# A change to a kernel

A Trainium2 kernel in raw Bass. Each change is traced through the code before it is run; then its result is given, and at the end why.

## The inputs

From the reference program:

~~~python
D_MODEL = 1024
BATCH = 1
SEQ = 256
DEPTH = 2
N_A_LAYERS = DEPTH // 2
N_B_LAYERS = DEPTH - N_A_LAYERS
EPS = 1e-6
PLE_DIM = 256
D_FF = ((8 * D_MODEL // 3 + 255) // 256) * 256
A_KEY_DIM = 128
A_HEADS = D_MODEL // A_KEY_DIM
A_VAL_DIM = D_MODEL // A_HEADS
A_WIDTH = A_HEADS * A_KEY_DIM
A_CHUNK = 64
B_HEADS = 16
B_NOPE = 128
B_ROPE = 64
B_VDIM = 128
B_Q_LORA = 512
B_KV_LORA = 256
Q_BLOCK = 128
ROPE_THETA = 10000.0
HEAD_DIM = 64
MOBA_HEADS = D_MODEL // (2 * HEAD_DIM)
NSA_HEADS = D_MODEL // (2 * HEAD_DIM)
NSA_KV_GROUPS = 2
NSA_HPG = NSA_HEADS // NSA_KV_GROUPS
MOBA_BLOCK = 256
MOBA_TOPK = 3
CMP_LEN = 32
CMP_STRIDE = 16
SLC_BLOCK = 64
SLC_TOPN = 16
WINDOW = 512
Q_CHUNK = 128
RMS_EPS = 1e-6
NEG = -1e9
FORCE_BONUS = 1e4
MOBA_W = MOBA_HEADS * HEAD_DIM
NSA_W = NSA_HEADS * HEAD_DIM
KV_W = NSA_KV_GROUPS * HEAD_DIM
SPLITS = [MOBA_W] * 4 + [NSA_W] + [KV_W] * 6 + [3 * NSA_HEADS] + [NSA_W]
D_IN = sum(SPLITS)
_drawn_inputs = setup_inputs
def setup_inputs(seed=0):
    out = dict(first_inputs(seed))
    for name, value in second_inputs(seed + 1).items():
        if name != "x":
            out[name + "_2"] = value
    return out
def setup_inputs(seed=0):
    import zlib
    import numpy as np
    out = dict(_drawn_inputs(seed))
    spreads = {}
    factors = {'a_out_gain': 4.461,
     'kv_norm_in': 8.0,
     'kv_latent_norm': 8.0,
     'b_q_norm': 8.0,
     'b_ada_2': 2.849,
     'pe_k_2': 8.0}
    for name, (base, spread) in spreads.items():
        noise = np.random.default_rng([zlib.crc32(name.encode()), seed]).standard_normal(out[name].shape)
        drawn = base * np.exp(spread * noise) if base else spread * noise
        out[name] = __import__('jax').numpy.asarray(drawn.astype(out[name].dtype))
    for name, factor in factors.items():
        out[name] = (out[name] * factor).astype(out[name].dtype)
    return out
~~~

## The kernel

This version passes the check below. Parts that the changes do not touch are left out, as marked.

~~~python
import numpy as np
import concourse.bass as bass
from concourse import mybir
F32 = mybir.dt.float32
F32R = mybir.dt.float32r
BF16 = mybir.dt.bfloat16
I32 = mybir.dt.int32
U32 = mybir.dt.uint32
ACT = mybir.ActivationFunctionType
ALU = mybir.AluOpType
AX = mybir.AxisListType
P = 128
T = 256
TB = T // P
D = 1024
KD = D // P
FF = 2816
# ... lines 18 to 22 left out
HC = CH // 2
NRAW = 2
# ... lines 25 to 27 left out
MOD = 2 * 3 * D // 4 // 256
# ... lines 29 to 31 left out
NOPE, ROPE, VDIM = 128, 64, 128
SCALE_B = float((NOPE + ROPE) ** -0.5)
HEADS_C = 8
DH = 64
GROUPS = 2
CMP_T = 15
# ... lines 38 to 71 left out
        self.at, self.count, self.last = at, {}, None
# ... lines 73 to 75 left out
        self.last = (sem, n)
# ... lines 77 to 81 left out
        self.last = (sem, self.count[sem.name])
# ... lines 83 to 85 left out
    for f, after in ((0, [("hgrn", 16), ("aout", 4)]), (1, [("ple0", 5), ("kvd", 2)]),
                     (2, [("dq", 2), ("kvup", 4), ("uq", 8), ("bout", 8)]), (3, [("ple1", 5)])):
# ... lines 88 to 94 left out
def build(nc, io, known):
# ... lines 96 to 113 left out
    hi_ready, lo_ready, pe_groups = sem["hi_ready"], sem["lo_ready"], sem["pe_groups"]
    act_steps, dve_steps, pool_steps = sem["act_steps"], sem["dve_steps"], sem["pool_steps"]
    gate_scaled, up_scaled, silu_ready = sem["gate_scaled"], sem["up_scaled"], sem["silu_ready"]
    hidden_ready, hidden_hi, hidden_lo = sem["hidden_ready"], sem["hidden_hi"], sem["hidden_lo"]
    def when(name):
        s, n = known[name] if known else ("pe_groups", 1)
        return sem[s], n
# ... lines 121 to 129 left out
    X = fixed("X", [P, KD, T])
# ... lines 131 to 136 left out
    ident_bf = fixed("ident_bf", [P, P], BF16)
# ... lines 138 to 162 left out
        def place(name, shape, dt=F32):
            size = int(np.prod(shape[1:])) * 4
            t = nc.alloc_sbuf_tensor_at(name, shape, dt, offset=pos[0])
            pos[0] += (size + 63) // 64 * 64
            assert pos[0] <= nc.sbuf_usable_end, (name, pos[0])
            return t
        return place, pos
    place, _ = at_offset(region)
    xtok = place("xtok", [P, TB, D])
    vrow0 = place("vrow0", [P, P])
    place, _ = at_offset(latent_at)
# ... lines 174 to 180 left out
    place, _ = at_offset(region)
# ... lines 182 to 189 left out
    place, _ = at_offset(region)
# ... lines 191 to 194 left out
    hg_v = place("hg_v", [P, TB, D])
# ... lines 196 to 201 left out
    place, _ = at_offset(region + KD * T * 4)
    hg_oh = place("hg_oh", [P, KD, T], F32R)
    place, _ = at_offset(region + 3 * KD * T * 4)
    hg_ol = place("hg_ol", [P, KD, T], F32R)
    place, _ = at_offset(region + 2 * KF * T * 4)
# ... lines 207 to 209 left out
    place, _ = at_offset(region)
# ... lines 211 to 213 left out
    place, _ = at_offset(sq_at + 2 * T * 4)
# ... lines 215 to 218 left out
    place, posn = at_offset(region)
# ... lines 220 to 224 left out
    vb = place("vb", [P, TB, HEADS_B * VDIM])
# ... lines 226 to 229 left out
    place, _ = at_offset(sq_at)
# ... lines 231 to 234 left out
    place, _ = at_offset(oh_at)
    oh = place("oh", [P, HEADS_B, T], F32R)
    place, _ = at_offset(ol_at)
    ol = place("ol", [P, HEADS_B, T], F32R)
    place, _ = at_offset(temp_at)
    sB = place("sB", [P, 3, 2, 3 * P])
    nmB = place("nmB", [P, 3, 4])
    denB = place("denB", [P, 3, 4])
    rdB = place("rdB", [P, 3, 4])
    place, _ = at_offset(sq_at)
    ptB = place("ptB", [P, 2, 2, 3 * P])
# ... lines 246 to 258 stand in the diff
    vcz = place("vcz", [16, GROUPS, 2, P])
    gates = place("gates", [P, TB, 24])
    cbias = place("cbias", [P, HEADS_C, TB, CMP_T], BF16)
    gh = place("gh", [DH, 64])
    gx = place("gx", [DH, 64])
    wc2 = place("wc2", [DH, 3, DH])
    temp_at = posn[0]
    kA = place("kA", [P, 4, T])
    win = place("win", [P, 2, 16, 2 * CMP_T])
    wc1 = place("wc1", [P, 2, 16, DH])
    place, _ = at_offset(temp_at)
    sC = place("sC", [P, 3, 2, 3 * P])
    ptC = place("ptC", [P, 2, 2, 3 * P])
# ... lines 272 to 275 left out
    place, _ = at_offset(latent_at)
    kc2 = place("kc2", [P, 2, GROUPS, T])
    place, _ = at_offset(y_at)
    y2 = place("y2", [P, KD, T])
    place, _ = at_offset(sq_at)
    bias = place("bias", [P, HEADS_C, T], BF16)
    place, _ = at_offset(sq_at + HEADS_C * T * 2)
# ... lines 283 to 289 stand in the diff
    def g_kv(k):
        return col0[:, 81 + k:82 + k]
    def g_latent(k):
        return col0[:, 89 + k:90 + k]
    def g_q(k):
        return col0[:, 91 + k:92 + k]
    def g_final(k):
# ... lines 297 to 309 left out
    def half_columns(c, h):
        return slice(HC * h, HC * h + (used[c][h] or 8)) if c in used else slice(HC * h, HC * (h + 1))
    def slot(w, c, k):
        rows, cols = k
        return w[:, c % NSLOT, 0:rows * cols].rearrange("p (k n) -> p k n", k=rows)
    WIN = ([("qm", j) for j in range(2)] + [("km", j) for j in range(2)] + [("vm", j) for j in range(2)]
           + [("zm", j) for j in range(2)] + [("qn", j) for j in range(2)]
           + [("kcvc", 0), ("kskw", 0), ("vsvw", 0), ("gl", 0)] + [("zn", j) for j in range(2)])
    ITEMS = [("moba", m, True, True) for m in range(4)]
    for m in range(4):
        ITEMS += [("win", m, True, False), ("slc", m, False, False), ("cmp", m, False, True)]
# ... lines 321 to 323 left out
    def _(sp):
# ... lines 325 to 327 left out
        def load(c, k, src):
            r, n = k
            if c in used:
                half_free(c, 1)
                dst = w_raw[:, c % NRAW, 0:r * n].rearrange("p (k n) -> p k n", k=r)
                sp.dma_start(dst, src.rearrange("(k p) n -> p k n", p=P)).then_inc(landed[c % NRAW][0], 16)
                return
            for h in range(2):
                load_half(c, h, r, src[r // 2 * P * h:r // 2 * P * (h + 1), :])
        def load_half(c, h, r, src, i2=0):
            half_free(c, h, i2)
            sp.dma_start(w_raw[:, c % NRAW, HC * h:HC * (h + 1)].rearrange("p (k n) -> p k n", k=r // 2),
                         src.rearrange("(k p) n -> p k n", p=P)).then_inc(landed[c % NRAW][h], 16)
        def load_ffn(f):
# ... lines 342 to 344 left out
            def pair(c, p, it):
                for part in range(2):
                    cols = bass.ds(part * FF + 256 * p + (0 if it is None else 256 * it), 256)
                    for h in range(2):
                        load_half(c + part, h, KD, w_in[D // 2 * h:D // 2 * (h + 1), cols], 0 if it is None else 4 * it)
# ... lines 350 to 358 left out
        def load_cols(name, w, width, cols, count=None):
            c = first[name]
            for j in range(count if count is not None else cols // width):
                load(c + j, (w.shape[0] // P, width), w[:, j * width:(j + 1) * width])
# ... lines 363 to 390 left out
        for u in range(8):
            c = first["uq"] + u
            half_free(c, 1)
            for at_, width in ((0, NOPE), (NOPE, ROPE)):
                for h in range(2):
                    src = io["b_w_uq"][0][:, (2 * u + h) * (NOPE + ROPE) + at_:(2 * u + h) * (NOPE + ROPE) + at_ + width]
                    col = 2 * at_ + h * width
                    sp.dma_start(w_raw[:, c % NRAW, 0:4 * 384].rearrange("p (k n) -> p k n", k=4)[:, :, col:col + width],
                                 src.rearrange("(k p) n -> p k n", p=P)).then_inc(landed[c % NRAW][0], 16)
# ... lines 400 to 402 left out
        for l in range(2):
            w = io["w_in_2"][l]
            for n, (name, j) in enumerate(WIN):
                if name in ("kskw", "vsvw"):
                    c = first[f"win{l}"] + n
                    for h in range(2):
                        half_free(c, h)
                        for i in range(2):
                            off = OFF[name[2 * i:2 * i + 2]]
                            dst = w_raw[:, c % NRAW, HC * h:HC * (h + 1)].rearrange("p (k n) -> p k n", n=256)[:, :, P * i:P * (i + 1)]
                            sp.dma_start(dst, w[D // 2 * h:D // 2 * (h + 1), off:off + P].rearrange("(k p) n -> p k n", p=P)).then_inc(landed[c % NRAW][h], 16)
                    continue
                width = 24 if name == "gl" else 256
# ... lines 416 to 422 left out
    def _(pool):
        did = Steps(at)
# ... lines 425 to 427 left out
        def modulation(f):
# ... lines 429 to 433 left out
            for j in range(MOD):
                acc = mod_acc[:, j, :]
                n = MOD_STEPS * (MOD * f + j)
                for half in range(2):
                    if n:
                        pool.wait_ge(steps, n)
                    cols = slice(256 * (MOD * (f % 2) + j), 256 * (MOD * (f % 2) + j + 1))
                    pool.dma_start(mod_raw[:, :, :], io["w_ada_2"][l][512 * half:512 * half + 512, cols].rearrange("(k p) n -> p k n", p=P)).then_inc(landed_, 16)
# ... lines 442 to 454 left out
        def levels():
# ... lines 456 to 459 left out
            for n, L in enumerate(LEVELS):
                for half, hs in enumerate((slice(0, 4), slice(4, 8))):
# ... lines 462 to 471 left out
            for half, hs in enumerate((slice(0, 4), slice(4, 8))):
# ... lines 473 to 501 left out
        for m in range(4):
            pool.wait_ge(*when(("sq", 9, m)))
            gain = col0[:, 95 + 2 * m:97 + 2 * m].unsqueeze(2).to_broadcast([P, 2, T])
            G.tensor_tensor(X[:, 2 * m:2 * m + 2, :], X[:, 2 * m:2 * m + 2, :], gain, ALU.mult).then_inc(*did(pool_steps, ("x_gain", m)))
        pool.wait_ge(*when(("rs", 8)))
        for m in (2, 3):
            pool.wait_ge(*when(("x_gain", m)))
            G.tensor_tensor(X[:, 2 * m:2 * m + 2, :], X[:, 2 * m:2 * m + 2, :], rep(rs[:, :], 2), ALU.mult).then_inc(*did(pool_steps, ("x", 9, m)))
# ... lines 510 to 516 stand in the diff
                pool.dma_start(wc1[:, kv, :, :], io[f"w_{name}1_2"][l].rearrange("(r p) e -> p r e", p=P)).then_inc(sem["cmp_landed"], 16)
                for n in ((0, 1), (2,))[kv]:
                    pool.dma_start(wc2[:, n, :], io[f"w_{name}2_2"][l]).then_inc(sem["cmp_landed"], 16)
            pool.wait_ge(*when(("rs", 10 + 2 * l)))
            for j in (2, 3):
                G.tensor_tensor(y2[:, 2 * j:2 * j + 2, :], y2[:, 2 * j:2 * j + 2, :], rep(rs[:, :], 2), ALU.mult).then_inc(*did(pool_steps, ("y2_scaled", l, j)))
    @block.scalar
    def _(act):
        did = Steps(at)
# ... lines 526 to 529 left out
        def load_others():
            for dst, src in others:
                act.dma_start(dst, src).then_inc(sem["others_landed"], 16)
# ... lines 533 to 536 left out
        def hi(c, it=None, halves=(0, 1)):
            if c >= n_chunks:
                return
            i2 = 0 if it is None else 32 * it
            i4 = 0 if it is None else 4 * it
            for h in halves:
# ... lines 543 to 545 left out
                cols = half_columns(c, h)
                A(w_hi[:, c % NSLOT, cols], w_raw[:, c % NRAW, cols], ACT.Copy).then_inc(*did(hi_ready))
        def norm(nu, v, gain, s, free, late=()):
            if free is not None:
# ... lines 550 to 552 left out
            for m in range(4):
                act.wait_ge(*when(("x", v, m)))
                for k in (2 * m, 2 * m + 1):
                    A(xh[:, k, :], X[:, k, :], ACT.Copy, scale=gain(k)).then_inc(*did(act_steps, ("xh", nu, k)))
            if free is None:
                hi(1)
            if s is not None:
                if s > 0:
                    act.wait_ge(*when(("sums", s - 1)))
                for m in range(4):
                    A(sq[:, 2 * m:2 * m + 2, :], X[:, 2 * m:2 * m + 2, :], ACT.Square).then_inc(*did(act_steps, ("sq", s, m)))
            for c in late:
                hi(c)
        def root(s):
# ... lines 567 to 569 left out
            A(std[:, :], bank[sums_bank(s)][:, 0:T], ACT.Sqrt, bias=eps[:, :], scale=1.0 / D).then_inc(*did(act_steps, ("std", s)))
        def ffn(f, nu, v, gain, s, free, late=(), aside=None, before_out=None, summed=False):
# ... lines 572 to 574 left out
            def pair(c, p, it=None):
                o = 0 if it is None else 2 * it
                hi(c + AHEAD, it)
                act.wait_ge(gate_scaled, n0 + p + 2 + o)
                if it is not None or p >= 2:
# ... lines 580 to 583 left out
                k = bass.ds(2 * p + (0 if it is None else 4 * it), 2)
                A(hh[:, k, :], hid_t[:, p % 2, :, :], ACT.Copy).then_inc(*did(hidden_hi))
            def first_pair():
                hi(c + AHEAD)
                hi(c + 1 + AHEAD)
                if s is not None:
# ... lines 590 to 641 left out
        for h in range(HEADS_A):
            A(hg_a[:, h, :], hg_a[:, h, :], ACT.Ln, bias=lb[:, h:h + 1], scale=oml[:, h:h + 1]).then_inc(*did(act_steps, ("ln", h)))
# ... lines 644 to 663 left out
        for m in range(4):
            act.wait_ge(*when(("osum", m)))
            A(hg_a[:, 2 * m:2 * m + 2, :], two(bank[m][:, :]), ACT.Ln, bias=eps[:, :], scale=1.0 / P).then_inc(*did(act_steps, ("oln", m)))
# ... lines 667 to 694 left out
        def last_squares(m):
            pair_ = slice(2 * m, 2 * m + 2)
            act.wait_ge(*when(("x", 8, m)))
            A(sq[:, pair_, :], X[:, pair_, :], ACT.Square).then_inc(*did(act_steps, ("sq", 8, m)))
            for k in (2 * m, 2 * m + 1):
                A(sq_f[:, k, :], X[:, k, :], ACT.Square, scale=g_final(k)).then_inc(*did(act_steps, ("sq", 9, m)))
# ... lines 701 to 707 left out
        def latent_split():
            act.wait_ge(*when("cksum"))
            A(std[:, :], bank[2][:, 0:T], ACT.Sqrt, bias=eps[:, :], scale=1.0 / 256).then_inc(*did(act_steps, "ckstd"))
# ... lines 711 to 722 left out
        for u in range(4):
            hi(first["kvup"] + u + AHEAD)
            for b in range(TB):
                act.wait_ge(*when(("v", u, b)))
                A(vb[:, b, 512 * u:512 * u + 512], bank[4 * (u % 2) + 2 + b][:, :], ACT.Copy).then_inc(*did(act_steps, ("vb", u, b)))
            if u == 0:
                act.wait_ge(*when("cqsum"))
                A(std2[:, :], bank[4][:, 0:T], ACT.Sqrt, bias=eps[:, :], scale=1.0 / 512).then_inc(*did(act_steps, "cqstd"))
# ... lines 731 to 735 left out
            hi(first["uq"] + u + AHEAD)
        def exps(item, b0, s, nm, den, width=None):
            act.wait_ge(*when(("max", item)))
            i = item[-1]
            if i >= 3:
                act.wait_ge(*when(("pt", item[:-1] + (i - 3,))))
# ... lines 742 to 748 stand in the diff
                    A(s[:, h, cols], src, ACT.Exp, bias=nm[:, 2 * t + h:2 * t + h + 1],
                      accum_out=den[:, 2 * t + h:2 * t + h + 1]).then_inc(*did(act_steps, ("exps", item)))
        def probs_t(item, buf, width):
            act.wait_ge(*when(("pt", item)))
            for h in range(2):
                A(buf[:, h, 0:width], bank[4 + h][:, 0:width], ACT.Copy).then_inc(*did(act_steps, ("ptcopy", item)))
        for i in range(8):
            exps(("b", i), 2 * (i % 2), sB[:, i % 3], nmB[:, i % 3], denB[:, i % 3])
# ... lines 757 to 771 left out
        def squares(v, s):
            for m in range(4):
# ... lines 774 to 776 left out
                A(sq[:, 2 * m:2 * m + 2, :], X[:, 2 * m:2 * m + 2, :], ACT.Square).then_inc(*did(act_steps, ("sq", s, m)))
# ... lines 778 to 781 left out
        A(std[:, :], std[:, :], ACT.Sqrt, bias=eps[:, :], scale=1.0 / D).then_inc(*did(act_steps, ("std", 9)))
        for l in range(2):
# ... lines 784 to 787 left out
            for k in range(KD):
                act.wait_ge(*when(("xn", l, k)))
                A(xh[:, k, :], sq[:, k, :], ACT.Identity, bias=mods[:, l, k:k + 1]).then_inc(*did(act_steps, ("xh", nu, k)))
            c0 = first[f"win{l}"]
            if l:
                hi(c0 + 2)
            for n, (name, j) in enumerate(WIN):
# ... lines 795 to 799 left out
                if name in ("zm", "zn"):
                    act.wait_ge(*when(("win", l, n)))
                    z = zm if name == "zm" else zn
                    A(z[:, 2 * j:2 * j + 2, :], two(bank[n % 8][:, :]), ACT.Silu).then_inc(*did(act_steps, ("z", l, n)))
                if name == "gl":
                    act.wait_ge(*when(("win", l, n)))
                    A(gates_f[:, :], bank[n % 8][0:24, 0:T], ACT.Sigmoid).then_inc(*did(act_steps, ("gates_f", l)))
            act.wait_ge(*when(("hid", l)))
            A(gh[:, 0:60], bank[0][0:DH, 0:60], ACT.Gelu_apprx_tanh).then_inc(*did(act_steps, ("gelu", l)))
            def tail(i):
                kind, m, start, stop = ITEMS[i]
                probs_t(("c", l, i), ptC[:, i % 2], 2 * P if kind == "cmp" else 3 * P)
            def y_hi(i):
                kind, m, start, stop = ITEMS[i]
                if stop:
                    k = m if kind == "moba" else 4 + m
                    act.wait_ge(*when(("y", l, k)))
                    A(xh[:, k, :], yC[:, k % 2, :], ACT.Copy).then_inc(*did(act_steps, ("yh", l, k)))
            for i, (kind, m, start, stop) in enumerate(ITEMS):
                exps(("c", l, i), 2 * (i % 2), sC[:, i % 3], nmC[:, i % 3], denC[:, i % 3], CMP_T if kind == "cmp" else None)
# ... lines 820 to 838 left out
    def _(pe):
        did = Steps(at)
        mm = nc.tensor.matmul
        release = {}
        def take(b):
            if b in release:
                pe.wait_ge(*when(release[b]))
# ... lines 846 to 853 left out
        def split(c, k, cols=None):
# ... lines 855 to 882 left out
        def columns(c, b, xs, waits, name, tiles=2, kd=KD, width=256):
# ... lines 884 to 886 left out
            if waits is not None:
# ... lines 888 to 895 left out
        def tokens(c, b, xs, name, cols, kd=KD, width=256):
# ... lines 897 to 916 left out
        def ffn(f, nu, s, aside=None, before_out=None):
# ... lines 918 to 921 left out
            def half(c, b, waits, it=None):
                pe.wait_ge(lo_ready, 2 * (c + 1) + (0 if it is None else 8 * it))
# ... lines 924 to 958 left out
            def rows(c, q, it=None, only=None):
                pe.wait_ge(lo_ready, 2 * (c + 1) + (0 if it is None else 8 * it))
                pe.wait_ge(hidden_lo, n0 + q + 1 + (0 if it is None else 4 * it))
# ... lines 962 to 994 left out
        nc.tensor.transpose(bank[4][:, 0:103], vrow0[0:103, :], ident[0:103, 0:103]).then_inc(*did(pe_groups, ("cols", 0)))
        release[4] = ("col", 0)
        pe.wait_ge(*when("memsets"))
        def aside():
            pe.wait_ge(sem["others_landed"], 16 * 3)
            for n, (rows_, cnt) in ((1, (vrow1, 88)), (2, (vrow2, 64))):
                nc.tensor.transpose(bank[4 + n][:, 0:cnt], rows_[0:cnt, :], ident[0:cnt, 0:cnt]).then_inc(*did(pe_groups, ("cols", n)))
                release[4 + n] = ("col", n)
        def positions():
            take(7)
            pe.wait_ge(*when("pos_f"))
            mm(bank[7][:, 0:T], ones[0:1, :], turns[0:1, :], start=True, stop=True).then_inc(*did(pe_groups, "pos"))
# ... lines 1007 to 1023 left out
        release[3] = "rst_copy"
# ... lines 1025 to 1034 left out
        def level(n):
            L, f = LEVELS[n], hg_f[n % 2]
            for m in range(2):
# ... lines 1038 to 1040 left out
                for i in range(8):
                    h, t = 4 * m + i // 2, i % 2
                    keys = f[:, h, t * P:(t + 1) * P]
# ... lines 1044 to 1076 left out
        for m in range(4):
            take(m)
            pe.wait_ge(*when(("osq", m)))
            mm(bank[m][:, :], ones[:, :], sq[:, 2 * m:2 * m + 2, :].rearrange("p a n -> p (a n)"), start=True, stop=True).then_inc(*did(pe_groups, ("osum", m)))
            release[m] = ("oln", m)
        columns(c0 + 15, 0, xs, None, ("pg", 3))
        release[0] = ("g", 3)
# ... lines 1084 to 1119 left out
        release[4] = "ck"
# ... lines 1121 to 1126 left out
        release[5] = "kr"
        sums(4)
        def latent_sums():
# ... lines 1130 to 1137 left out
            mm(bank[3][:, 0:T], const[:, C_PERM:C_PERM + P], kr[:, :], start=True, stop=True).then_inc(*did(pe_groups, "krswap"))
# ... lines 1139 to 1147 left out
        for u in range(4):
# ... lines 1149 to 1151 left out
            b0 = 4 * (u % 2)
# ... lines 1153 to 1175 left out
        def swap(u):
# ... lines 1177 to 1179 left out
            mm(bank[b][:, 0:T], const[:, C_PERM:C_PERM + P], qraw[:, u % 2, :], start=True, stop=True).then_inc(*did(pe_groups, ("qswap", u)))
            release[b] = ("q_sin", u)
        for u in range(8):
# ... lines 1183 to 1185 left out
            b0 = 2 * (u % 2)
# ... lines 1187 to 1203 left out
        def transposes(item, p):
            for h in range(2):
                take(4 + h)
            pe.wait_ge(*when(("probs", item)))
# ... lines 1208 to 1211 left out
            last.then_inc(*did(pe_groups, ("pt", item)))
        def scores_b(i):
            pe.wait_ge(*when(("qr", i)))
            b0 = 2 * (i % 2)
# ... lines 1216 to 1278 left out
        release[sums_bank(9)] = "mean_f"
        for l in range(2):
# ... lines 1281 to 1283 left out
            c0 = first[f"win{l}"]
            for n, (name, j) in enumerate(WIN):
                c, b = c0 + n, n % 8
                key = ("win", l, n)
                if name in ("qm", "km", "qn", "zm", "zn"):
                    columns(c, b, xs, xwait(nu) if n == 0 else None, key)
                    release[b] = ("z", l, n) if name[0] == "z" else ("proj", l, n)
                elif name in ("vm", "vsvw"):
                    tokens(c, b, xs, key, slice(0, 256))
                    release[b] = ("proj", l, n)
                elif name == "gl":
# ... lines 1295 to 1299 left out
                    last.then_inc(*did(pe_groups, key))
                    at[("chunk", c)] = at[key]
                    release[b] = ("gates_f", l)
                elif name in ("kcvc", "kskw"):
                    columns(c, b, xs, None, key)
                    release[b] = ("proj", l, n)
                if n == 14:
                    take(5)
                    for t in range(TB):
# ... lines 1309 to 1311 left out
                if name in ("kskw", "gl"):
# ... lines 1313 to 1315 left out
                    mm(bank[half_][:, :], const[:, C_SWAP:C_SWAP + P], kA[:, 2 * half_:2 * half_ + 2, :].rearrange("p a n -> p (a n)"),
                       start=True, stop=True).then_inc(*did(pe_groups, ("kB", l, half_)))
                    release[half_] = ("kB_used", l, half_)
            take(0)
            pe.wait_ge(sem["cmp_landed"], 80 * (l + 1))
            for kv in range(2):
                pe.wait_ge(*when(("windows", l, kv)))
                for r in range(16):
                    last = mm(bank[0][0:DH, 30 * kv:30 * kv + 30], wc1[:, kv, r, :], win[:, kv, r, :], start=(r == 0), stop=(r == 15))
# ... lines 1325 to 1328 left out
            mm(bank[1][:, 0:30], wc2[:, 0:2, :].rearrange("p a n -> p (a n)"), gh[:, 0:30], start=True, stop=True).then_inc(*did(pe_groups, ("kcmp", l)))
            release[1] = ("kcz", l)
            take(2)
            for g in range(GROUPS):
                last = mm(bank[2][0:CMP_T, g * DH:(g + 1) * DH], gh[:, 30 + 15 * g:45 + 15 * g], wc2[:, 2, :], start=True, stop=True)
            last.then_inc(*did(pe_groups, ("vcmp", l)))
            release[2] = ("vcz", l)
            def scores_c(i):
                kind, m, _, _ = ITEMS[i]
                g = m // 2
                q = qm if kind == "moba" else qs
                b0 = 2 * (i % 2)
                if i == 0:
                    pe.wait_ge(*when(("attn", l)))
                    pe.wait_ge(*when(("z", l, 15)))
                if kind == "cmp":
                    take(b0)
                    for t in range(TB):
                        last = mm(bank[b0][:, t * 2 * CMP_T:(t + 1) * 2 * CMP_T], q[:, m, t * P:(t + 1) * P], kcz[:, g, :, 0:CMP_T], start=True, stop=False)
                        last = mm(bank[b0][:, t * 2 * CMP_T:(t + 1) * 2 * CMP_T], ident_bf[:, :], cbias[:, 2 * m:2 * m + 2, t, :], start=False, stop=True)
# ... lines 1349 to 1361 stand in the diff
                for h in range(2):
                    take(4 + h)
                pe.wait_ge(*when(("probs", ("c", l, i))))
                for h in range(2):
                    for t in range(TB):
                        last = nc.tensor.transpose(bank[4 + h][0:16, t * P:(t + 1) * P], sC[:, i % 3, h, 16 * t:16 * t + 16], ident)
                    release[4 + h] = ("ptcopy", ("c", l, i))
                last.then_inc(*did(pe_groups, ("pt", ("c", l, i))))
            def values_c(i):
                kind, m, start, stop = ITEMS[i]
                g = m // 2
                k = m if kind == "moba" else 4 + m
                b = 6 + k % 2
                pe.wait_ge(*when(("ptcopy", ("c", l, i))))
                if start:
                    take(b)
                o = bank[b][:, 0:T]
# ... lines 1379 to 1391 stand in the diff
            def wout(k):
                pe.wait_ge(*when(("yl", l, k)))
                for j in range(4):
                    c = first[f"wout{l}"] + j
                    if k == 0:
                        take(j)
# ... lines 1398 to 1427 left out
        for m in range(4):
            take(m)
            pe.wait_ge(*when(("x", 11, m)))
            for t in range(TB):
                for k in (2 * m, 2 * m + 1):
                    last = nc.tensor.transpose(bank[m][:, t * T + k % 2 * P:t * T + k % 2 * P + P], X[:, k, t * P:(t + 1) * P], ident)
            last.then_inc(*did(pe_groups, ("xout", m)))
    @block.vector
    def _(dve):
        did = Steps(at)
        V = nc.vector
        def lo(c, it=None, halves=(0, 1)):
            if c >= n_chunks:
                return
            for h in halves:
                dve.wait_ge(hi_ready, 2 * c + h + 1 + (0 if it is None else 8 * it))
                cols = half_columns(c, h)
                V.tensor_tensor(w_lo[:, c % NSLOT, cols], w_raw[:, c % NRAW, cols], f32(w_hi[:, c % NSLOT, cols]), ALU.subtract).then_inc(*did(lo_ready))
        def norm(nu, gain, late=()):
            for k in range(KD):
                dve.wait_ge(*when(("xh", nu, k)))
                V.scalar_tensor_tensor(xl[:, k, :], X[:, k, :], gain(k), f32(xh[:, k, :]), ALU.mult, ALU.subtract).then_inc(*did(dve_steps, ("xl", nu, k)))
# ... lines 1450 to 1456 left out
        def modulation(f):
            dve.wait_ge(*when(("modsum", f)))
            n = slice(2 * MOD * f, 2 * MOD * (f + 1))
            V.tensor_tensor(mods[:, :, :].rearrange("p l n -> p (l n)")[:, n], bank[2][:, 0:2 * MOD], col1[:, n], ALU.add).then_inc(*did(dve_steps, ("mod", f)))
        def ffn(f, nu, v, gain, s, late=(), aside=None, before_out=None):
# ... lines 1462 to 1467 left out
            def pair(c, p, it=None):
                o = 0 if it is None else 2 * it
                o4 = 0 if it is None else 4 * it
# ... lines 1471 to 1516 left out
            for m in range(4):
                dve.wait_ge(*when(("ffn_out", f, m)))
                V.scalar_tensor_tensor(X[:, 2 * m:2 * m + 2, :], two(bank[4 + m][:, :]), 0.5, X[:, 2 * m:2 * m + 2, :], ALU.mult, ALU.add).then_inc(*did(dve_steps, ("x", v + 1, m)))
        for m in range(4):
# ... lines 1521 to 1523 left out
            V.tensor_copy(X[:, 2 * m:2 * m + 2, :], two(bank[m][:, :])).then_inc(*did(dve_steps, ("x", 0, m)))
        V.memset(small[:, 50:51], 0.0).then_inc(*did(gate_scaled))
        V.memset(small[:, 51:52], 0.0).then_inc(*did(up_scaled))
        dve.wait_ge(*when(("cols", 0)))
        V.tensor_copy(col0[:, 0:103], bank[4][:, 0:103]).then_inc(*did(dve_steps, ("col", 0)))
        def aside():
            dve.wait_ge(sem["others_landed"], 16 * 3)
            V.tensor_copy(turns[0:1, :], pos_i[0:1, :]).then_inc(*did(dve_steps, "pos_f"))
            V.tensor_copy(ident_bf[:, :], ident).then_inc(*did(dve_steps))
            for n, (col, cnt) in ((1, (col1, 88)), (2, (col2, 64))):
                dve.wait_ge(*when(("cols", n)))
# ... lines 1535 to 1546 left out
        def angles():
# ... lines 1548 to 1558 left out
            src = ang
            for part in (part1, part2, part3):
                dve.wait_ge(*did.last)
                V.scalar_tensor_tensor(red[:, :], turns[:, :], -part, src[:, :], ALU.mult, ALU.add).then_inc(*did(dve_steps))
                src = red
# ... lines 1564 to 1667 left out
        def add_x(v, name, b0):
            for j in range(4):
# ... lines 1670 to 1672 left out
                V.tensor_tensor(X[:, 2 * j:2 * j + 2, :], X[:, 2 * j:2 * j + 2, :], two(bank[b0 + j][:, :]), ALU.add).then_inc(*did(dve_steps, ("x", v, j)))
# ... lines 1674 to 1681 left out
        def ple(l, nu, v, s):
# ... lines 1683 to 1687 left out
            def finish(j):
# ... lines 1689 to 1692 left out
                V.tensor_tensor(X[:, pair_, :], X[:, pair_, :], pg[:, pair_, :], ALU.add).then_inc(*did(dve_steps, ("x", v + 1, j)))
# ... lines 1694 to 1715 left out
        def latent_split():
# ... lines 1717 to 1724 left out
            for h in range(2):
                rows_ = slice(h * ROPE, (h + 1) * ROPE)
                V.tensor_tensor(krz[rows_, h, :], kr_t[rows_, 0, :], kr_t[rows_, 1, :], ALU.add).then_inc(*did(dve_steps))
# ... lines 1728 to 1773 left out
        def maxima(item, b0, nm):
            for t in range(TB):
                dve.wait_ge(*when(("s", item, t)))
                V.tensor_reduce(nm[:, 2 * t:2 * t + 2], two(bank[b0 + t][:, 0:2 * (t + 1) * P]), AX.X, ALU.max, negate=True).then_inc(*did(dve_steps, ("max", item)))
        def maxima_b(i):
            maxima(("b", i), 2 * (i % 2), nmB[:, i % 3])
        def weigh(item, s, den, rd, gate=None, valid=False, width=None):
            dve.wait_ge(*when(("exps", item)))
# ... lines 1782 to 1786 left out
            if gate is not None:
# ... lines 1788 to 1790 left out
            for h in range(2):
                for t in range(TB):
                    cols = (slice(0, P) if t == 0 else slice(P, 3 * P)) if width is None else slice(16 * t, 16 * t + width)
                    V.tensor_scalar(s[:, h, cols], s[:, h, cols], rd[:, 2 * t + h:2 * t + h + 1], None, ALU.mult).then_inc(*did(dve_steps, ("probs", item)))
# ... lines 1795 to 1811 left out
        for m in range(4):
            dve.wait_ge(*when(("bout", m)))
            V.tensor_tensor(X[:, 2 * m:2 * m + 2, :], X[:, 2 * m:2 * m + 2, :], two(bank[m][:, :]), ALU.add).then_inc(*did(dve_steps, ("x", 6, m)))
# ... lines 1815 to 1821 left out
        for m in (0, 1):
            dve.wait_ge(*when(("x_gain", m)))
            V.tensor_tensor(X[:, 2 * m:2 * m + 2, :], X[:, 2 * m:2 * m + 2, :], rep(rs[:, :], 2), ALU.mult).then_inc(*did(dve_steps, ("x", 9, m)))
        for l in range(2):
# ... lines 1826 to 1832 left out
            def scaled(k):
                V.scalar_tensor_tensor(sq[:, k, :], X[:, k, :], gpre[:, k:k + 1], rs[:, :], ALU.mult, ALU.mult).then_inc(*did(dve_steps, ("xn", l, k)))
# ... lines 1835 to 1843 left out
                lo(first["win1"] + 2)
            dve.wait_ge(*did.last)
            dve.wait_ge(*when(("zeros", l)))
            def slope(h):
                return float(2.0 ** (-8.0 * (h + 1) / HEADS_C))
            for h in range(HEADS_C):
                V.scalar_tensor_tensor(bias[:, h, :], const[:, C_DIST:C_DIST + T], -slope(h), const[:, C_DMASK:C_DMASK + T], ALU.mult, ALU.add).then_inc(*did(dve_steps))
# ... lines 1851 to 1860 stand in the diff
                b = n % 8
                key, done = ("win", l, n), ("proj", l, n)
                src = two(bank[b][:, :])
                if name in ("qm", "qn"):
                    dve.wait_ge(*when(key))
                    q = qm if name == "qm" else qs
# ... lines 1867 to 1879 stand in the diff
                    at[done] = at[("kA", l, 0)]
                elif name == "kskw":
                    dve.wait_ge(*when(key))
                    V.tensor_copy(kA[:, 2:4, :], src).then_inc(*did(dve_steps, ("kA", l, 1)))
# ... lines 1884 to 1893 stand in the diff
                    for g, low, high in ((0, kA[:, 0:2, :], kB), (1, kB, kA[:, 0:2, :])):
                        V.tensor_copy(kc2[0:DH, :, g, :], low[0:DH, :, :]).then_inc(*did(dve_steps))
                        V.tensor_copy(kc2[DH:P, :, g, 0:T - 1], high[DH:P, :, 1:T]).then_inc(*did(dve_steps, ("kB_used", l, 0)))
                    dve.wait_ge(*did.last)
                    for kv in range(2):
                        pe_col = col2[:, 32 * kv + 16 * l:32 * kv + 16 * l + 16]
                        for g in range(GROUPS):
                            for a in range(2):
                                toks = kc2[:, kv, g, 16 * a:16 * a + 240].rearrange("p (t r two) -> p t r two", r=8, two=2)[:, :, :, 0]
# ... lines 1903 to 1914 stand in the diff
                V.tensor_copy(kcz[rows_, :, h, 0:CMP_T], bank[1][rows_, 0:30].rearrange("p (g t) -> p g t", g=GROUPS)).then_inc(*did(dve_steps, ("kcz", l)))
            dve.wait_ge(*when(("vcmp", l)))
            for h in range(2):
                V.tensor_copy(vcz[0:CMP_T, :, h, h * DH:(h + 1) * DH], bank[2][0:CMP_T, 0:P].rearrange("p (g d) -> p g d", g=GROUPS)).then_inc(*did(dve_steps, ("vcz", l)))
            nc.vector.memset(small[:, 48:49], 0.0).then_inc(*did(dve_steps, ("attn", l)))
            def maxima_c(i):
                kind, m, _, _ = ITEMS[i]
                s_, nm = sC[:, i % 3], nmC[:, i % 3]
# ... lines 1923 to 1929 stand in the diff
                dve.wait_ge(*when(("s", item, 1)))
                for t in range(TB):
                    V.tensor_reduce(nm[:, 2 * t:2 * t + 2], two(bank[b0][:, 30 * t:30 * t + 30]), AX.X, ALU.max, negate=True).then_inc(*did(dve_steps, ("max", item)))
            def weigh_c(i):
                kind, m, _, _ = ITEMS[i]
                gate = None
                if kind != "moba":
                    branch = {"cmp": 0, "slc": 1, "win": 2}[kind]
                    gate = gates[:, :, :].rearrange("p t (h b) -> p t h b", b=3)[:, :, 2 * m:2 * m + 2, branch]
                weigh(("c", l, i), sC[:, i % 3], denC[:, i % 3], rdC[:, i % 3], gate, kind == "cmp", CMP_T if kind == "cmp" else None)
            def gated(i):
                kind, m, _, stop = ITEMS[i]
                if stop:
                    k = m if kind == "moba" else 4 + m
                    z = (zm if kind == "moba" else zn)[:, m, :]
# ... lines 1945 to 1947 left out
            def gated_lo(i):
                kind, m, _, stop = ITEMS[i]
                if stop:
                    k = m if kind == "moba" else 4 + m
# ... lines 1952 to 1975 left out
            for j in range(4):
                pair_ = slice(2 * j, 2 * j + 2)
# ... lines 1978 to 1982 left out
                V.tensor_tensor(X[:, pair_, :], X[:, pair_, :], y2[:, pair_, :], ALU.add).then_inc(*did(dve_steps, ("x", 10 + l, j)))
# ... lines 1984 to 1996 left out
def kernel(**inputs):
# ... lines 1998 to 2001 left out
    def program(known):
        nc = _bacc.Bacc("TRN2", target_bir_lowering=False, num_devices=1)
        io = {n[3:]: nc.dram_tensor(n, a.shape, _mybir.dt.from_np(a.dtype), kind="ExternalInput").ap() for n, a in arrays.items()}
        io["out"] = nc.dram_tensor("out_0", (1, T, D), _mybir.dt.float32, kind="ExternalOutput").ap()
# ... lines 2006 to 2010 left out
~~~

## The check

Each version is built for the chip and then run in the instruction-level simulator with its race detector on. The run must end, and the outputs must be finite and agree with the reference within bounds. A version can fail by a data race, a semaphore race, a deadlock, NaN or inf, wrong values, a read of memory that it has not written, or a refusal by the build. The simulator fills memory that was never written with NaN and refuses most reads of bytes that still belong to an earlier tile.

## Change 1, to the kernel above

~~~diff
--- before.py
+++ after.py
@@ -246,13 +246,13 @@
     place, posn = at_offset(region)
     qm = place("qm", [P, 4, T])
     qs = place("qs", [P, 4, T])
-    kmz = place("kmz", [P, 4, 2, T])
-    ksz = place("ksz", [P, GROUPS, 2, T])
-    kwz = place("kwz", [P, GROUPS, 2, T])
+    km = place("km", [P, 4, T])
+    ksd = place("ksd", [P, GROUPS, T])
+    kwd = place("kwd", [P, GROUPS, T])
     y_at = posn[0]
-    vmz = place("vmz", [P, TB, HEADS_C, P])
-    vsz = place("vsz", [P, TB, GROUPS, 2, P])
-    vwz = place("vwz", [P, TB, GROUPS, 2, P])
+    vmt = place("vmt", [P, TB, HEADS_C, DH])
+    vst = place("vst", [P, TB, GROUPS, DH])
+    vwt = place("vwt", [P, TB, GROUPS, DH])
     zm = place("zm", [P, 4, T])
     zn = place("zn", [P, 4, T])
     kcz = place("kcz", [P, GROUPS, 2, 16])
@@ -283,7 +283,8 @@
     gates_f = place("gates_f", [24, T])
     place, _ = at_offset(region)
     otok = place("otok", [P, TB, D])
-    bank = [nc.alloc_psum_tensor(f"bank{i}", [P, 512], F32) for i in range(8)]
+    twin = [nc.alloc_psum_tensor(f"twin{i}", [P, 2, 512], F32) for i in range(4)]
+    bank = [twin[i // 2][:, i % 2, :] for i in range(8)]
     ident = const[:, C_IDENT:C_IDENT + P]
     def g_norm(l, g):
         return lambda k: col0[:, (l * 4 + g) * KD + k:(l * 4 + g) * KD + k + 1]
@@ -510,7 +511,7 @@
         pool.wait_ge(*when(("sums", 9)))
         for l in range(2):
             pool.wait_ge(*when(("x", 9 + l, 3)))
-            for z in (kmz, vmz, ksz, kwz, vsz, vwz, kcz, vcz):
+            for z in (kcz, vcz):
                 last = nc.gpsimd.memset(z[tuple(slice(None) for _ in z.shape)], 0.0).then_inc(*did(pool_steps))
             nc.gpsimd.memset(small[:, 32:33], 0.0).then_inc(*did(pool_steps, ("zeros", l)))
             for kv, name in enumerate(("ck", "cv")):
@@ -742,7 +743,9 @@
             for h in range(2):
                 for t in range(TB):
                     n = (t + 1) * P
-                    if width is None:
+                    if width is None and item[0] == "c":
+                        src, cols = bank[b0 + h][:, t * P:t * P + n], slice(t * P, t * P + n)
+                    elif width is None:
                         src, cols = bank[b0 + t][:, h * n:(h + 1) * n], slice(t * P, t * P + n)
                     else:
                         src, cols = bank[b0][:, (2 * t + h) * width:(2 * t + h + 1) * width], slice(16 * t, 16 * t + width)
@@ -1349,13 +1352,21 @@
                     last.then_inc(*did(pe_groups, ("s", ("c", l, i), 1)))
                     release[b0] = ("exps", ("c", l, i))
                     return
-                kz = {"moba": kmz[:, m], "slc": ksz[:, g], "win": kwz[:, g]}[kind]
+                keys = {"moba": km[:, m], "slc": ksd[:, g], "win": kwd[:, g]}[kind]
+                for h in range(2):
+                    take(b0 + h)
                 for t in range(TB):
-                    b, n = b0 + t, (t + 1) * P
-                    take(b)
-                    mm(bank[b][:, 0:2 * n], q[:, m, t * P:(t + 1) * P], kz[:, :, 0:n], start=True, stop=False)
-                    mm(bank[b][:, 0:2 * n], ident_bf[:, :], bias[:, 2 * m:2 * m + 2, T - n:T], start=False, stop=True).then_inc(*did(pe_groups, ("s", ("c", l, i), t)))
-                    release[b] = ("exps", ("c", l, i))
+                    for h in range(2):
+                        rows_ = slice(h * DH, (h + 1) * DH)
+                        mm(bank[b0 + h][:, t * P:t * P + (t + 1) * P], q[rows_, m, t * P:(t + 1) * P], keys[rows_, 0:(t + 1) * P],
+                           start=True, stop=False, skip_group_check=True)
+                for t in range(TB):
+                    for h in range(2):
+                        last = mm(bank[b0 + h][:, t * P:t * P + (t + 1) * P], ident_bf[:, :], bias[:, 2 * m + h, T - (t + 1) * P:T],
+                                  start=False, stop=True, skip_group_check=True)
+                    last.then_inc(*did(pe_groups, ("s", ("c", l, i), t)))
+                for h in range(2):
+                    release[b0 + h] = ("exps", ("c", l, i))
             def transposes_c(i):
                 if ITEMS[i][0] != "cmp":
                     return transposes(("c", l, i), sC[:, i % 3])
@@ -1379,13 +1390,11 @@
                 for h in range(2):
                     if kind == "cmp":
                         last = mm(o, vcz[0:CMP_T, g, h, :], ptC[0:CMP_T, i % 2, h, 0:T], start=False, stop=(h == 1), skip_group_check=True)
-                        continue
-                    v = {"moba": [vmz[:, t, 2 * m + h, :] for t in range(TB)],
-                         "slc": [vsz[:, t, g, h, :] for t in range(TB)], "win": [vwz[:, t, g, h, :] for t in range(TB)]}[kind]
-                    block0 = lambda: mm(o, v[0], ptC[:, i % 2, h, 0:T], start=(start and h == 0), stop=(stop and h == 1), skip_group_check=True)
-                    block1 = lambda: mm(o[:, P:T], v[1], ptC[:, i % 2, h, T:T + P], start=False, stop=False, skip_group_check=True)
-                    for product in ((block0, block1) if h == 0 else (block1, block0)):
-                        last = product()
+                for t in range(TB if kind != "cmp" else 0):
+                    for h in range(2):
+                        v = {"moba": vmt[:, t, 2 * m + h, :], "slc": vst[:, t, g, :], "win": vwt[:, t, g, :]}[kind]
+                        rows_, cols = slice(h * DH, (h + 1) * DH), slice(t * P, T)
+                        last = mm(bank[b][rows_, cols], v, ptC[:, i % 2, h, t * T:T + t * P], start=(start and t == 0), stop=(stop and t == 1), skip_group_check=True)
                 last.then_inc(*did(pe_groups, ("oc", l, i)))
                 if stop:
                     release[b] = ("y", l, k)
@@ -1851,10 +1860,6 @@
                 V.scalar_tensor_tensor(cbias[:, h, :, :].rearrange("p a n -> p (a n)"), const[:, C_CMPD:C_CMPD + 2 * CMP_T], -slope(h),
                                        const[:, C_CMPM:C_CMPM + 2 * CMP_T], ALU.mult, ALU.add).then_inc(*did(dve_steps))
             c0 = first[f"win{l}"]
-            def zero_padded(dst, src, key):
-                for h in range(2):
-                    rows_ = slice(h * DH, (h + 1) * DH)
-                    V.tensor_copy(dst[rows_, :, h, :], src[rows_, :, :]).then_inc(*did(dve_steps, key))
             for n, (name, j) in enumerate(WIN):
                 if n + AHEAD < 16:
                     lo(c0 + n + AHEAD)
@@ -1867,13 +1872,10 @@
                     V.tensor_scalar(q[:, 2 * j:2 * j + 2, :], src, float(DH ** -0.5), None, ALU.mult).then_inc(*did(dve_steps, done))
                 elif name == "km":
                     dve.wait_ge(*when(key))
-                    zero_padded(kmz[:, 2 * j:2 * j + 2, :, :], src, done)
+                    V.tensor_copy(km[:, 2 * j:2 * j + 2, :], src).then_inc(*did(dve_steps, done))
                 elif name == "vm":
                     dve.wait_ge(*when(key))
-                    for t in range(TB):
-                        for h in range(2):
-                            V.tensor_copy(vmz[:, t, 4 * j + h:4 * j + 4:2, h * DH:(h + 1) * DH],
-                                          src[:, t, :].rearrange("p (m h d) -> p m h d", h=2, d=DH)[:, :, h, :]).then_inc(*did(dve_steps, done))
+                    V.tensor_copy(vmt[:, :, 4 * j:4 * j + 4, :], src.rearrange("p t (h d) -> p t h d", d=DH)).then_inc(*did(dve_steps, done))
                 elif name == "kcvc":
                     dve.wait_ge(*when(key))
                     V.tensor_copy(kA[:, 0:2, :], src).then_inc(*did(dve_steps, ("kA", l, 0)))
@@ -1884,10 +1886,8 @@
                     at[done] = at[("kA", l, 1)]
                 elif name == "vsvw":
                     dve.wait_ge(*when(key))
-                    for which, vz in enumerate((vsz, vwz)):
-                        for h in range(2):
-                            V.tensor_copy(vz[:, :, :, h, h * DH:(h + 1) * DH],
-                                          src[:, :, which * P:(which + 1) * P].rearrange("p t (g d) -> p t g d", g=GROUPS)).then_inc(*did(dve_steps, done))
+                    for which, v in enumerate((vst, vwt)):
+                        V.tensor_copy(v[:, :, :, :], src[:, :, which * P:(which + 1) * P].rearrange("p t (g d) -> p t g d", g=GROUPS)).then_inc(*did(dve_steps, done))
                 if name == "vsvw":
                     dve.wait_ge(*when(("kB", l, 0)))
                     kB = two(bank[0][:, :])
@@ -1903,12 +1903,12 @@
                                 dst = win[:, kv, 8 * a:8 * a + 8, CMP_T * g:CMP_T * (g + 1)].rearrange("p r t -> p t r")
                                 V.tensor_tensor(dst, toks, rep(pe_col[:, 8 * a:8 * a + 8], CMP_T), ALU.add).then_inc(*did(dve_steps, ("windows", l, kv)))
             dve.wait_ge(*when(("kB", l, 1)))
-            for which, kz in ((0, ksz), (1, kwz)):
+            for which, kd in ((0, ksd), (1, kwd)):
                 here, there = kA[:, 2 + which, :], bank[1][:, which * T:(which + 1) * T]
                 for g in range(GROUPS):
                     for h in range(2):
                         rows_ = slice(h * DH, (h + 1) * DH)
-                        V.tensor_copy(kz[rows_, g, h, :], (here if g == h else there)[rows_, :]).then_inc(*did(dve_steps, ("kB_used", l, 1)))
+                        V.tensor_copy(kd[rows_, g, :], (here if g == h else there)[rows_, :]).then_inc(*did(dve_steps, ("kB_used", l, 1)))
             dve.wait_ge(*when(("kcmp", l)))
             for h in range(2):
                 rows_ = slice(h * DH, (h + 1) * DH)
@@ -1923,7 +1923,10 @@
                 b0 = 2 * (i % 2)
                 item = ("c", l, i)
                 if kind != "cmp":
-                    return maxima(item, b0, nm)
+                    for t in range(TB):
+                        dve.wait_ge(*when(("s", item, t)))
+                        V.tensor_reduce(nm[:, 2 * t:2 * t + 2], twin[i % 2][:, :, t * P:t * P + (t + 1) * P], AX.X, ALU.max, negate=True).then_inc(*did(dve_steps, ("max", item)))
+                    return
                 if i >= 3:
                     dve.wait_ge(*when(("pt", ("c", l, i - 3))))
                 V.memset(s_[:, :, 0:32], 0.0).then_inc(*did(dve_steps))
~~~

### Trace

1. Hunks in order.
 - Buffers: `kmz/ksz/kwz` become `km/ksd/kwd` without the zero-padded head axis; `vmz/vsz/vwz` become `vmt/vst/vwt` with DH=64 columns. Everything placed after them moves down.
 - PSUM: eight `bank` tensors become four `twin` tensors of [128, 2, 512], with `bank[i]` a view of one half.
 - Pool: in the loop over `z`, memsets remain for `kcz, vcz` only.
 - ACT `exps`: items "c" without width read `bank[b0 + h]`, columns t*P onward.
 - PE `scores_c`: K=64 products per head into `bank[b0 + h]`, then the bias products.
 - PE `values_c`: M=64 outputs on partition halves.
 - DVE: helper `zero_padded` goes; `km`, `vmt`, `vst/vwt`, `ksd/kwd` are plain copies.
 - DVE `maxima_c`: reads both banks through `twin[i % 2]`, one wait per t.

2. Space and overlap. `vmt` takes 2·8·64·4 = 4096 bytes, `vst` and `vwt` 1024 each, `zm` and `zn` 4096 each. Every replaced buffer shrank, so no total grows. `y2` at `y_at` is 8·256·4 = 8192 bytes. It formerly covered exactly `vmz`; it now covers `vmt`, `vst`, `vwt` and the first 2048 bytes of `zm`. Is `zm` still live when `y2` is written? The first writer of `y2` is in left-out lines. `zm` is read by `gated` for the moba items, i=0..3, and `wout(k)` waits for `("yl", l, k)`, so output values covering every k follow those reads. For the next layer, `zm` is written after projections of `xh`, which derive from X after `y2` was added. Nothing printed breaks this.

3. Unwritten bytes after the memsets go. `km[:, 2j:2j+2, :]` for j=0,1 fills all four slots, on 128 partitions. `vmt[:, :, 4j:4j+4, :]` fills heads 0..7. `vst` and `vwt` are written whole. `ksd[rows_, g, :]` over g and h fills both halves of both groups. No pad remains to be read. `kcz` and `vcz` keep their memsets, and `dve.wait_ge(*when(("zeros", l)))` still has its producer. No read of unwritten bytes is found here.

4. Shapes and operands. For t=1, h=1, `q[64:128, m, 128:256]` is [64, 128] and `keys[64:128, 0:256]` is [64, 256]; the output is columns 128:384 of `bank[b0+1]`, 256 wide and within one bank. Both operands start at partition 64, as a row tile needs. The tensor-engine page of the Trainium skill takes the row group from the operands' start partitions. Heads h=0 and h=1 use different row tiles but different banks, b0 and b0+1, so the rule against two row tiles writing one bank at once is kept.

5. Values. For t=0 the weights are `ptC[..., 0:256]` into columns 0:256; for t=1 `ptC[..., 256:384]` into columns 128:256. The h=0 output is partitions 0:64 and h=1 is 64:128. Can the two `start` products clear each other? The zero region covers written quadrants only: 0-1 for h=0, 2-3 for h=1. The t=1 products carry no start and add. For "win", "slc", "cmp" only the first starts. This part adds correctly.

6. Score accumulation, i=0, b0=0, PE order by program:
 - t=0 h=0: bank 0 columns 0:128, `start=True`; t=0 h=1: bank 1, same columns.
 - t=1 h=0: bank 0 columns 128:384, `start=True`; t=1 h=1: bank 1, same columns.
 - bias t=0: columns 0:128 of banks 0 and 1, `start=False`.
 - bias t=1: columns 128:384 of banks 0 and 1, `start=False`.
 Does the bias for t=0 find its written bits set? The PSUM page of the Trainium skill says a starting matmul clears the bits of the whole 2 KiB bank on the quadrants written. All outputs have 128 partitions, so the t=1 start clears the bits of columns 0:128 as well. The bias for t=0 then overwrites instead of adding. The query-key scores of tokens 0..127 vanish for every moba, slc and win item, leaving finite bias values. `skip_group_check=True` on all of them leaves no group check to object. The removed code had each t in its own bank, with start and bias adjacent.

7. Reader of those banks. After the bias for t=0, `last.then_inc(*did(pe_groups, ("s", ("c", l, i), t)))` fires on the h=1 product. `maxima_c` runs `dve.wait_ge(*when(("s", item, t)))` with t=0, then reduces `twin[i % 2][:, :, 0:128]`, which touches banks 0 and 1. PE next issues bias t=1 into bank 0, columns 128:384, then into bank 1. What orders that write against the DVE read? The DVE wait is only for the count of t=0, and the PE has no wait between the two t trips; both `take` calls precede all products. Nothing orders them.
 The columns are disjoint, 0:128 against 128:384. The same PSUM page states that a TensorE write and a VectorE read of one bank and quadrant collide even at disjoint columns, and gives the rule of guarding by bank. The old code put t=0 in bank b0 and t=1 in b0+1, so the early read touched a bank already finished. The cmp path, with both t in one bank, waits for `("s", item, 1)` before reading either. The new path has one bank holding both t but keeps the early wait.

8. A middle trip, i=5 (slc, m=0): b0=2, `twin[1]`, banks 2 and 3. The same pair recurs: DVE reads banks 2 and 3 after t=0 while the bias for t=1 is being written. The last item, i=15, is cmp and does not take this path.

9. Remaining readers. `exps` waits for `("max", item)`, whose last count is after t=1, so all writes to both banks are complete. Its columns 0:128 and 128:384 of `bank[b0 + h]` match the writes. `release[b0 + h] = ("exps", ...)` makes the later owner wait. Each half of a twin is still one whole bank, and other uses index `bank[i]` as two-dimensional. `maxima_c` itself reads a two-bank operand [128, 2, n] from one PSUM tensor, with a [128, 2] SBUF output; that is one PSUM input.

10. Weighing. Two faults are present. Step 7 is an unordered PE write and DVE read of the same bank, first met at layer 0, item 0, while the program runs; no semaphore edge removes it on any schedule. Step 6 gives bias-only scores for the first token block, which can be noticed only when outputs are compared. The bank conflict should therefore be reported first. If the detector counted only overlapping bytes, the wrong values of step 6 would remain, so a pass is very unlikely.

Verdict before the run: it fails with a data race (chance of passing: 3 in 100).

### Result

The version failed with a data race.

~~~text
PsumBankConflict: PSUM bank conflict (core 0): DVE READ(twin0) and the earlier PE WRITE(twin0) both use PSUM bank 0, partitions 0-31, and nothing orders them: the earlier instruction is PE instruction #10010 and engine DVE is only synchronized with PE instructions through #10009.
Prior Instruction I-10857 :  PE Matmult out=[dt.float32@twin0_set+128:[[1024, 128], [1, 256]]] in=[dt.bfloat16@bias_165_set:[[2048, 128], [1, 256]], dt.bfloat16@ident_bf_58_set:[[128, 128], [1, 128]]] start_tensor_calc=False stop_tensor_calc=True tile_size=(128, 128) tile_position=(0, 0) 
Current Instruction I-14814 : DVE TensorReduce wait:S[pe_groups]>=346 out=[dt.float32@nmC_159_set:[[12, 128], [1, 2]]] in=[dt.float32@twin0_set:[[1024, 128], [512, 2], [1, 128]]] op=AluOpType.max axis=AxisListType.X negate=True  update:S[dve_steps]++1
~~~

## Trying a fix

Step 7 names this race: PE #10010 is the h=0, t=1 bias write of bank 0 at +128, while DVE reaches only #10009. Waiting for ("s", item, 1) covers both banks' last writes. Step 6 names the second fault; only t=0 may start.

~~~diff
--- before.py
+++ after.py
@@ -1360,5 +1360,5 @@
                         rows_ = slice(h * DH, (h + 1) * DH)
                         mm(bank[b0 + h][:, t * P:t * P + (t + 1) * P], q[rows_, m, t * P:(t + 1) * P], keys[rows_, 0:(t + 1) * P],
-                           start=True, stop=False, skip_group_check=True)
+                           start=(t == 0), stop=False, skip_group_check=True)
                 for t in range(TB):
                     for h in range(2):
@@ -1924,6 +1924,6 @@
                 item = ("c", l, i)
                 if kind != "cmp":
+                    dve.wait_ge(*when(("s", item, 1)))
                     for t in range(TB):
-                        dve.wait_ge(*when(("s", item, t)))
                         V.tensor_reduce(nm[:, 2 * t:2 * t + 2], twin[i % 2][:, :, t * P:t * P + (t + 1) * P], AX.X, ALU.max, negate=True).then_inc(*did(dve_steps, ("max", item)))
                     return
~~~

The later wait orders all eight score writes before either reduction, and PE needs nothing from DVE between them, so no deadlock arises. The t=0 start clears each bank's bits; the t=1 product overwrites columns 128:384, and both biases then add. Counts and space stay unchanged. What remains is a fault the race hid, such as the y2 and zm overlap or the mix of 64-row products and full-array bias products. Chance of passing: 88 in 100.

The patched version passed the check.

The patched version passes, so the pair in the message is ordered in the simulator; it was not run on a chip. The later wait cures the race and gives up letting the t=0 reduction start before the t=1 bias products. `start=(t == 0)` was not tested alone, so the run does not prove that it was needed. The smaller buffers, the dropped memsets and the two-bank operand stay. The t=0 increment could go too: no printed wait of a "c" item needs it now.

## Why change 1 failed

The deciding rule is the PSUM page's in the Trainium skill: guard by bank and quadrant, since disjoint columns do not help. Before the change, `bank[b0 + t]` gave each t its own bank, which protected both the early wait and the second `start=True`. A chip would be exposed too: the page reports a `PSUM_COLLISION` error and mostly wrong data for the colliding read when the accesses overlap.

The trace in hindsight. The forecast was right. Step 7 decided it and holds. Step 6's fault is real by the PSUM page, but the failing run stopped at the race, so its effect on the outputs was not seen; the patched version lacks it through `start=(t == 0)`. Step 2 (the life of `zm` under `y2`) and step 9 (the last count of `("max", item)`) rested partly on left-out lines. The patched version passes with the smaller buffers, the dropped memsets and the two-bank operand unchanged, which settles those doubts for the simulator.

To carry over. When two blocks that had a PSUM bank each are packed into one, order every read by another engine against every matmul into the same bank and quadrant, here by waiting for the last one. While the groups are open at once, keep `start` only on the first matmul there. Both the collision and the bit clearing act on bank and quadrant rather than on columns.
